# A change to a kernel

A Trainium2 kernel in raw Bass. Each change is traced through the code before it is run; then its result is given, and at the end why.

## The inputs

From the reference program:

~~~python
D_MODEL = 1024
BATCH = 1
SEQ = 256
DEPTH = 2
DEC_BATCH = 8
DEC_SEQ = 4
PAST_LEN = 2048
PAGE_SIZE = 128
N_MIXERS = 2
N_MLSTM_LAYERS = (DEPTH + 1) // 2
N_CMLP_LAYERS = DEPTH // 2
MLSTM_PROJ = 2
MLSTM_INNER = MLSTM_PROJ * D_MODEL
MLSTM_HEADS = 4
MLSTM_HEAD_DIM = MLSTM_INNER // MLSTM_HEADS
QKV_BLOCK = 4
N_QKV_BLOCKS = MLSTM_INNER // QKV_BLOCK
CONV_WIDTH = 4
MLSTM_CHUNK = 64
STAB_INIT = -1e30
CMLP_CHUNK = 128
CMLP_HIDDEN = 4 * D_MODEL
CMLP_HALF = CMLP_HIDDEN // 2
CMLP_GROUPS = 8
CMLP_GROUP_DIM = CMLP_HALF // CMLP_GROUPS
MOE_GROUPS = 4
MOE_EXPERTS_PER_GROUP = 8
MOE_TOP_GROUPS = 1
MOE_TOP_K = 2
MOE_HIDDEN = 512
kernel_name = 'mlstm_gmlp_hier_moe_decoder_step'
~~~

The reference program's inputs, by name, type and shape:

~~~text
x_prompt: float32 [1, 256, 1024]
x_sample: float32 [8, 4, 1024]
state_mlstm_C: float32 [1, 8, 4, 512, 512]
state_mlstm_n: float32 [1, 8, 4, 512]
state_mlstm_m: float32 [1, 8, 4]
state_mlstm_conv: float32 [1, 8, 3, 2048]
norm_mix: float32 [2, 1024]
norm_ffn: float32 [2, 1024]
norm_final: float32 [1024]
mlstm_w_up: float32 [1, 1024, 4096]
mlstm_conv_w: float32 [1, 4, 2048]
mlstm_conv_b: float32 [1, 2048]
mlstm_w_q: float32 [1, 512, 4, 4]
mlstm_w_k: float32 [1, 512, 4, 4]
mlstm_w_v: float32 [1, 512, 4, 4]
mlstm_w_ig: float32 [1, 6144, 4]
mlstm_b_ig: float32 [1, 4]
mlstm_w_fg: float32 [1, 6144, 4]
mlstm_b_fg: float32 [1, 4]
mlstm_skip: float32 [1, 2048]
mlstm_hn_w: float32 [1, 4, 512]
mlstm_w_down: float32 [1, 2048, 1024]
cmlp_w_in: float32 [1, 1024, 4096]
cmlp_b_in: float32 [1, 4096]
cmlp_ln_w: float32 [1, 2048]
cmlp_ln_b: float32 [1, 2048]
cmlp_w_s: float32 [1, 8, 128, 128]
cmlp_b_s: float32 [1, 8, 128]
cmlp_w_out: float32 [1, 2048, 1024]
cmlp_b_out: float32 [1, 1024]
moe_w_rg: float32 [2, 1024, 4]
moe_b_rg: float32 [2, 4]
moe_w_re: float32 [2, 4, 1024, 8]
moe_b_re: float32 [2, 4, 8]
moe_w_gate: float32 [2, 4, 8, 1024, 512]
moe_w_up: float32 [2, 4, 8, 1024, 512]
moe_w_down: float32 [2, 4, 8, 512, 1024]
~~~

## The kernel

This version passes the check below. Parts that the changes do not touch are left out, as marked.

~~~python
from contextlib import ExitStack
import concourse.bass as bass
from concourse import mybir
F32 = mybir.dt.float32
BF16 = mybir.dt.bfloat16
I32 = mybir.dt.int32
ALU = mybir.AluOpType
ACT = mybir.ActivationFunctionType
AX = mybir.AxisListType
P = 128
D = 1024
KD = D // P
NPROMPT = 256
NB = 8
SB = 4
NS = NB * SB
NT = NPROMPT + NS
TOK = [(0, 128), (128, 128), (256, NS)]
INNER = 2048
KI = INNER // P
H = 4
DH = INNER // H
MH = DH // P
XE = 3 + NPROMPT + NB * 7
XS = 3 + NPROMPT
KSCALE = DH ** -0.5
G = 4
EPG = 8
NE = G * EPG
F = 512
MF = F // P
CAP = 32
ROUNDS = NT // CAP
QUAD = 4 * CAP
QUADS = NE // 4
# ... lines 36 to 42 stand in the diff
RING = 6
NEG = -1.0e30
ZLAG = 9
UPD = [(5, 6, 1, 2)[n % 4] for n in range(28)] + [5, 6, 5, 6]
UPD_BEFORE = [max([m for m in range(n) if UPD[m] == UPD[n]], default=None) for n in range(32)]
SPREAD = (1, 2, 3, 0)
EARLIER = 1024.0
def build(nc, A, O):
    with ExitStack() as ctx:
        def sb(name, shape, dt=F32):
            return ctx.enter_context(nc.sbuf_tensor(name, shape, dt))
        sems = {}
        def s(name):
            if name not in sems:
                sems[name] = ctx.enter_context(nc.semaphore("s_" + name))
            return sems[name]
        def at(t, off, *dims):
            n = 1
            for d in dims:
                n *= d
            v = t[:, off:off + n]
            if len(dims) == 1:
                return v
            if len(dims) == 2:
                return v.rearrange("p (a b) -> p a b", b=dims[1])
            return v.rearrange("p (a b c) -> p a b c", b=dims[1], c=dims[2])
        B = [ctx.enter_context(nc.psum_tensor(f"bank{i}", [P, 512], F32)) for i in range(8)]
        xT = sb("xT", [P, KD, NT])
# ... lines 71 to 100 stand in the diff
        dden = small[:, 5:8]
        slotw = small[:, 8:20]
        mvsd = small[:, 20:32]
        gfold = small[:, 50:58]
# ... lines 105 to 127 stand in the diff
        snum = at(high, 1024, DH)
        wk8 = at(high, 2048, 512).bitcast(BF16).rearrange("p (a d) -> p a d", a=2)
        v8 = at(high, 2560, 512).bitcast(BF16).rearrange("p (a d) -> p a d", a=2)
        y16 = at(high, 3072, 512).bitcast(BF16).rearrange("p (a d) -> p a d", a=2)
        spread = at(high, 3584, 2, P)
        fold = at(high, 3840, NS)
        prod = at(high, 3872, 8)
        notp = at(high, 3880, 4)
        cvout = at(high, 0, INNER)
        vtok = at(high, 6144, 3, DH)
        wk = at(high, 7680, 3, DH)
# ... lines 139 to 143 left out
        qz = at(high, 10048, MH, NT)
        vtr = at(high, 10048, 2, NT)
        wqkv = at(high, 10048 + 576, 4, 48)
        nraw = at(high, 11200, 512)
        cst = at(high, 11200, 2, DH)
        iota = rows[:, 0:QUAD]
        iota32 = rows[:, 128:160]
        thr8 = rows[:, 160:168]
        place0 = rows[:, 168:170]
# ... lines 153 to 168 stand in the diff
        uT = at(arena, 4608, KI, NT)
        vT = at(arena, 0, KI, NT)
        lnwb = at(arena, 0, 2, INNER)
# ... lines 172 to 184 stand in the diff
        vec_rows = [("norm_mix", 16), ("norm_ffn", 16), ("norm_final", 8), ("mlstm_conv_w", 64), ("mlstm_conv_b", 16),
                    ("cmlp_b_out", 8), ("mlstm_skip", 16), ("mlstm_hn_w", 16), ("cmlp_b_in", 32)]
        c = 0
        for name, n in vec_rows:
            V[name] = c
            c += n
        def vec(name, k):
            return vecs[:, V[name] + k:V[name] + k + 1]
        NORM = [V["norm_mix"], V["norm_ffn"], V["norm_mix"] + 8, V["norm_ffn"] + 8, V["norm_final"]]
        place = {}
        count = [0] * RING
        for key, slots in (("up", [0, 1, 2, 0]), ("z", [2, 0, 1, 3]),
                           ("down", [4, 5, 3, 4]), ("in", [0, 1, 2, 3, 4, 5, 0, 1]), ("out", [2, 3, 4, 5])):
            for j, slot in enumerate(slots):
                count[slot] += 1
                place[key, j] = (slot, 16 * count[slot])
        def page(key, j):
            return ring[:, place[key, j][0], :]
        def landed(eng, key, j):
# ... lines 204 to 211 stand in the diff
            o = PAGE // 2 * (q % 2)
# ... lines 213 to 218 stand in the diff
            def load(key, j, src, dst=None):
                slot, _ = place[key, j]
                sp.dma_start(page(key, j) if dst is None else dst, src).then_inc(s(f"page_landed{slot}"), 16)
            w_up = A["mlstm_w_up"][0].rearrange("(k p) n -> p k n", p=P)
            w_dn = A["mlstm_w_down"][0].rearrange("(k p) n -> p k n", p=P)
            w_in = A["cmlp_w_in"][0].rearrange("(k p) n -> p k n", p=P)
            w_out = A["cmlp_w_out"][0].rearrange("(k p) n -> p k n", p=P)
# ... lines 226 to 229 left out
            def load_state(q):
                sp.dma_start(cview(q), state(A["state_mlstm_C"], q)).then_inc(s(f"c_landed{q % 6}"), 16)
            for j, (t0, n) in enumerate(TOK):
                src = A["x_prompt"][0, t0:t0 + n, :] if j < 2 else A["x_sample"].rearrange("b s n -> (b s) n")
                sp.dma_start(xtok[0:n, j, :], src).then_inc(s("x_landed"), 16)
            sp.dma_start(gpk[:], A["norm_ffn"].rearrange("i (p k) -> p i k", k=KD)).then_inc(s("gpk_landed"), 16)
            for name, n in vec_rows:
                c0 = V[name]
                half, r0 = (0, c0) if c0 < 128 else (1, c0 - 128)
                a = A[name]
                flat = a if len(a.shape) == 1 else a.rearrange({2: "a b -> (a b)", 3: "a b c -> (a b c)"}[len(a.shape)])
                sp.dma_start(raw_vec[r0:r0 + n, half, :], flat.rearrange("(r p) -> r p", p=P)) \
# ... lines 242 to 246 left out
            sp.wait_ge(s("xm_mm"), 4)
            load("up", 3, w_up[:, :, 1536:2048], k8(page("up", 3)))
            for q in range(6):
                sp.wait_ge(s("xm_mm"), 4 * (q // 2 + 2))
                load_state(q)
            for q in range(NB * H + 1):
                if q < NB * H:
                    sp.wait_ge(s("c_new"), MH * (q + 1))
                    sp.dma_start(state(O["C_s"], q), cview(q)).then_inc(s(f"c_stored{q % 2}"), 16)
                if q > 0:
                    r = q - 1
                    sp.wait_ge(s(f"c_stored{r % 2}"), 16 * (r // 2 + 1))
                    if r + 6 < NB * H:
                        load_state(r + 6)
                    elif r % 2 == 1:
                        load_z((r - 27) // 2)
            sp.wait_ge(s("num_mm"), 2 * H)
            for i in range(2):
                sp.wait_ge(s(f"cp_stored{i}"), 16 * 8)
            sp.wait_ge(s("cv_stored"), 32)
            load_z(3)
            for j in range(4):
                if j == 2:
                    sp.wait_ge(s("z_mm"), 16)
                elif j == 3:
                    sp.wait_ge(s("down_mm"), 2)
                load("down", j, w_dn[:, :, 256 * j:256 * j + 256], k16(page("down", j)))
            def experts(L, base):
                gate = A["moe_w_gate"].rearrange("i g e (p k) f -> (i g e) p k f", p=P)
# ... lines 276 to 311 stand in the diff
                load("in", j, w_in[:, :, c:c + 512], k8(page("in", j)))
                if j == 3:
                    sp.wait_ge(s("moe_add"), last * (2 * KD) + 2 * KD)
                    sp.dma_start(raw_ws, A["cmlp_w_s"][0].rearrange("g t s -> t g s")).then_inc(s("ws_landed"), 16)
                    sp.dma_start(bsb.rearrange("p g t -> p (g t)"),
                                 A["cmlp_b_s"].rearrange("o g t -> o (g t)").to_broadcast([P, CG * P])) \
                        .then_inc(s("bs_landed"), 16)
            for j in range(4):
                sp.wait_ge(s("in_mm"), 4 * (j + 3))
                load("out", j, w_out[:, :, 256 * j:256 * j + 256], k16(page("out", j)))
                if j == 1:
# ... lines 323 to 333 stand in the diff
            sp.wait_ge(s("y_ready"), 6)
            sp.dma_start(O["y_s"].rearrange("b s n -> (b s) n"), ytok[0:NS, 2, :]).then_inc(s("y_stored"), 16)
            sp.wait_ge(s("y_stored"), 48)
            sp.wait_ge(s("np_stored"), 16 * H)
        @block.gpsimd
        def _(pool):
            chain = [0]
            def link(ins):
                chain[0] += 1
                ins.then_inc(s("pool_chain"), 1)
                pool.wait_ge(s("pool_chain"), chain[0])
            def keep(t, pattern, base, mult, fill=0.0, op=ALU.is_ge):
                return pool.affine_select(out=t, in_=t, compare_op=op, fill=fill, base=base,
                                          pattern=pattern, channel_multiplier=mult)
            link(pool.memset(ident[:], 0.0))
            keep(ident[:], [[-1, P]], 0, 1, 1.0, ALU.not_equal).then_inc(s("consts"), 1)
            pool.memset(ones[:], 1.0).then_inc(s("consts"), 1)
# ... lines 351 to 358 stand in the diff
            pool.memset(eps5, 1e-5).then_inc(s("consts"), 1)
# ... lines 360 to 367 stand in the diff
                for i in range(4):
                    pool.tensor_tensor(
                        bd[:, n, :, :].rearrange("p m (n d) -> p m n d", d=4)[:, :, :, i],
                        wqkv[:, i, 16 * n:16 * n + 16].unsqueeze(2).to_broadcast([P, KI, 32]),
                        bmask[:].unsqueeze(1).to_broadcast([P, KI, 32]), ALU.mult).then_inc(s("bd"), 1)
            pool.wait_ge(s("gate_part"), KI)
            pool.wait_ge(s("bd"), 12)
            pool.memset(qz, 0.0).then_inc(s("qz_zero"), 1)
            n_in = A["state_mlstm_n"][0].rearrange("b h d -> h b d")
            n_out = O["n_s"][0].rearrange("b h d -> h b d")
            for h in range(2):
                pool.dma_start(nrow[:, h, :], n_in[h]).then_inc(s(f"n_landed{h}"), 16)
# ... lines 380 to 387 left out
            for h in range(H):
                pool.wait_ge(s("e_ready"), 3 * (h + 1))
                keep(ew[:, 0:128], [[1, P]], 0, -1).then_inc(s("e_masked"), 1)
                keep(ew[:, 256:384], [[1, P]], 0, -1).then_inc(s("e_masked"), 1)
                es = ew[0:NS, 384:416].rearrange("p (b t) -> p b t", t=SB)
                link(keep(es, [[SB, NB], [1, SB]], 0, -1))
                keep(es, [[-SB, NB], [0, SB]], 0, 1).then_inc(s("e_masked"), 1)
                pool.wait_ge(s("ns_out"), h + 1)
                pool.dma_start(n_out[h], nrow[:, h % 2, :]).then_inc(s(f"n_stored{h % 2}"), 16)
                if h + 2 < H:
                    pool.wait_ge(s(f"n_stored{h % 2}"), 16 * (h // 2 + 1))
                    pool.dma_start(nrow[:, h % 2, :], n_in[h + 2]).then_inc(s(f"n_landed{h % 2}"), 16)
            for i in range(2):
                pool.wait_ge(s(f"n_stored{i}"), 32)
            pool.wait_ge(s("m_stored"), 32)
            pool.wait_ge(s("gates_pe"), 2)
            pool.iota(iota, [[1, QUAD]], base=0, channel_multiplier=0,
# ... lines 405 to 412 left out
            keep(wsT, [[0, CG], [1, P]], 0, -1).then_inc(s("ws_masked"), 1)
# ... lines 414 to 417 left out
        def _(act):
            def get(dst, src):
                act.dma_start(dst, src, allow_slow_non_contiguous=True).then_inc(s("raw_landed"), 16)
            for n, name in enumerate(("mlstm_w_q", "mlstm_w_k", "mlstm_w_v")):
                get(raw_qkv[16 * n:16 * n + 16], A[name][0].rearrange("(m n) c d -> m (n c d)", m=KI))
            for n, name in enumerate(("mlstm_w_ig", "mlstm_w_fg")):
                get(raw_if[0:48, n, :], A[name][0].rearrange("(t p) h -> t (p h)", p=P))
            get(raw_re[0:64], A["moe_w_re"].rearrange("i g (k p) e -> (i g k) (p e)", p=P))
            get(raw_rg[0:16], A["moe_w_rg"].rearrange("i (k p) g -> (i k) (p g)", p=P))
            get(raw_conv[0:24], A["state_mlstm_conv"][0].rearrange("b c n -> (b c) n"))
            get(nraw[0:32], A["state_mlstm_n"][0].rearrange("b h d -> (b h) d"))
            get(m0[:], A["state_mlstm_m"][0].rearrange("b h -> h b"))
            get(gb[:, 0:1], A["mlstm_b_ig"].rearrange("o h -> h o"))
            get(gb[:, 1:2], A["mlstm_b_fg"].rearrange("o h -> h o"))
# ... lines 432 to 434 left out
            def norm(n):
                act.wait_ge(s("ss"), n // 2 + 1)
                act.activation(stdv, B[7][:, 0:NT], ACT.Sqrt, bias=eps6, scale=1.0 / D).then_inc(s("std"), 1)
            act.wait_ge(s("consts"), 6)
            norm(0)
            for m in range(KI + 1):
                if m < KI:
                    act.wait_ge(s("xm_mm"), m + 1)
                    act.activation(xe[:, m, 3:XS], B[m % 4][:, 0:NPROMPT], ACT.Copy).then_inc(s("xm_out"), 1)
# ... lines 444 to 446 left out
                    act.activation(xms[:, m, :], B[m % 4][:, NPROMPT:NT], ACT.Copy).then_inc(s("xm_out"), 1)
                if m > 0:
                    c = m - 1
                    act.wait_ge(s("conv"), c + 1)
                    act.activation(xc[:, c, 0:NPROMPT], ctmp[:, c % 2, 0:NPROMPT], ACT.Silu).then_inc(s("xc"), 1)
                    act.activation(xc[:, c, NPROMPT:NT].rearrange("p (b s) -> p b s", s=SB),
                                   sample_view(ctmp[:, c % 2, :])[:, :, 0:4], ACT.Silu).then_inc(s("xc"), 1)
# ... lines 454 to 462 left out
            act.wait_ge(s("consts"), 8)
# ... lines 464 to 467 left out
            act.activation(gt[0:4, 1, :], B[0][0:4, 0:NT], ACT.Identity, bias=gb[:, 0:1]).then_inc(s("gates_act"), 1)
            act.activation(gt[0:4, 2, :], B[1][0:4, 0:NT], ACT.Identity, bias=gb[:, 1:2]).then_inc(s("gates_act"), 1)
# ... lines 470 to 472 left out
            act.wait_ge(s("consts"), 2)
            act.activation(gt[0:4, 3, :], gt[0:4, 4, :], ACT.Ln, bias=ones[0:4, 0:1]).then_inc(s("gates_act"), 1)
            act.wait_ge(s("gates_pe"), 2)
            for j, (_, n) in enumerate(TOK):
                b = B[2][0:n, 128 * j:128 * j + 128]
                act.activation(tm[0:n, j, 0:4], b[:, 0:4], ACT.Copy).then_inc(s("tm"), 1)
                act.activation(tm[0:n, j, 4:8], b[:, 32:36], ACT.Exp, scale=-1.0).then_inc(s("tm"), 1)
                act.activation(tm[0:n, j, 8:12], b[:, 96:100], ACT.Exp).then_inc(s("tm"), 1)
            act.activation(decn[:], B[3][0:NB, 0:H], ACT.Exp).then_inc(s("tm"), 1)
            act.wait_ge(s("tm"), 10)
            for h in range(H):
                act.wait_ge(s("bc_mm"), h + 1)
                act.activation(decb[:, h, :], B[0][:, NT:NT + 8], ACT.Exp).then_inc(s("bc_exp"), 1)
                act.activation(ibc[:, h, :], B[0][:, NT + 8:NT + 8 + NS], ACT.Exp).then_inc(s("bc_exp"), 1)
# ... lines 487 to 490 left out
                act.activation(ew[:, 256:384], B[0][:, 128:256], ACT.Exp, scale=-1.0, bias=tm[:, 1, h:h + 1]) \
                    .then_inc(s("e_ready"), 1)
                act.activation(ew[0:NS, 384:416], B[0][0:NS, 256:288], ACT.Exp, scale=-1.0,
                               bias=tm[0:NS, 2, h:h + 1]).then_inc(s("e_ready"), 1)
# ... lines 495 to 497 left out
                for j, (_, n) in enumerate(TOK):
                    act.activation(vtok[0:n, j, :], B[4 + j][0:n, :], ACT.Copy).then_inc(s("vtok"), 1)
                for n in range(4):
# ... lines 501 to 503 left out
                    elif n >= 2:
                        act.wait_ge(s("parts"), 8 * h + 2 * (n - 1))
                    act.activation(y16[:, n % 2, :], B[SPREAD[n]][:, :], ACT.Copy).then_inc(s("y1"), 1)
                def prompt_state_out(i):
                    n = MH * h + i
# ... lines 509 to 520 left out
                if h > 0:
                    act.wait_ge(s("np_stored"), 16 * h)
                act.activation(nst[:], B[0][0:1, :], ACT.Copy).then_inc(s("np_out"), 1)
# ... lines 524 to 526 left out
                act.dma_start(O["n_p"][0, :, h, :], nst[:]).then_inc(s("np_stored"), 16)
                act.wait_ge(s("rden"), 2 * h + 1)
                for j in range(2):
                    act.activation(hhp[h][:, j, :], B[1 + j][:, :], ACT.Copy, scale=rden[:, j:j + 1]) \
# ... lines 531 to 534 left out
            for m in range(KI):
                act.wait_ge(s("z_mm"), m + 1)
                act.activation(zs[:, m, :], B[m % 4][:, 0:NT], ACT.Silu).then_inc(s("zs"), 1)
# ... lines 538 to 542 left out
            def moe(L, base):
# ... lines 544 to 547 left out
                    act.activation(hT[:, m, :], xT[:, m, :], ACT.Square).then_inc(s("sq"), 1)
                act.wait_ge(s("logits_mm"), L + 1)
                act.activation(lgT[64:65, :], B[7][64:65, 0:NT], ACT.Sqrt, bias=eps6[64:65], scale=1.0 / D) \
                    .then_inc(s("lgT"), 1)
                table_of(ACT.Exp)
                act.wait_ge(s("rs"), L + 1)
                for n in range(6):
# ... lines 555 to 561 stand in the diff
                act.activation(rt[:, 320:332], rt[:, 300:312], ACT.Exp).then_inc(s("router_act"), 1)
                act.activation(rt[:, 343:346], rt[:, 340:343], ACT.Exp).then_inc(s("router_act"), 1)
                def silu_gate(pair, j):
                    act.wait_ge(s("gu_mm"), pair + 1)
                    act.activation(sg[64:P, j, :].rearrange("c (k p) -> c k p", k=MF),
                                   B[j][0:64, :].rearrange("c (p k) -> c k p", k=MF), ACT.Silu).then_inc(s("sg"), 1)
                def outputs_out(quad):
                    act.wait_ge(s("y_mm"), quad * 2 + 2)
                    for c in range(2):
                        act.activation(ysb[:, c, :], B[4 + c][:, :], ACT.Copy).then_inc(s("y_out"), 1)
# ... lines 572 to 578 left out
                last = act.value_load(table[0:1, L:L + 1], min_val=TURNS - 1, max_val=ROUNDS * TURNS - 1)
                with act.Fori(1, last + 1) as b:
                    quad((b + base) * 2)
                    quad((b + base) * 2 + 1)
                return base + last
            last = moe(0, 0)
            table_of(ACT.Sqrt)
            for k in range(KD):
                act.wait_ge(s("moe_add"), last * (2 * KD) + (KD + k + 1))
# ... lines 588 to 593 left out
            for m in range(2 * KI):
                act.wait_ge(s("in_scaled"), m + 1)
                dst = vT[:, m, :] if m < KI else uT[:, m - KI, :]
                act.activation(dst, scaled[:, m % 2, :], ACT.Gelu_apprx_tanh,
                               bias=vec("cmlp_b_in", (m + KI) % (2 * KI))).then_inc(s("gelu"), 1)
                if m == KI + 3:
                    for j, (_, n) in enumerate(TOK):
                        act.wait_ge(s("mv"), 12 + j + 1)
                        act.activation(mvc[0:n, j, 1:2], mvc[0:n, j, 1:2], ACT.Sqrt, bias=eps5[0:n]) \
                            .then_inc(s("hsd"), 1)
            last = moe(1, last + 1)
            table_of(ACT.Sqrt)
            for k in range(KD):
                act.wait_ge(s("moe_add"), last * (2 * KD) + (KD + k + 1))
                act.activation(hT[:, k, :], xT[:, k, :], ACT.Square).then_inc(s("sq"), 1)
            act.wait_ge(s("ss"), 3)
            act.activation(lgT[64:65, :], B[7][64:65, 0:NT], ACT.Sqrt, bias=eps6[64:65], scale=1.0 / D) \
                .then_inc(s("lgT"), 1)
        @block.tensor
        def _(pe):
# ... lines 614 to 620 left out
            pe.wait_ge(s("consts"), 1)
# ... lines 622 to 630 left out
            tr(B[2][:, 128:192], raw_vec[0:64, 1, :], ident[0:64, 0:64]).then_inc(s("raw_tr"), 1)
            pe.wait_ge(s("consts"), 2)
# ... lines 633 to 676 left out
            def router_behind(L):
# ... lines 678 to 687 left out
                def after(m):
# ... lines 689 to 693 left out
            dense("up", 4, 4, 512, KD, lambda k: hT[:, k, :], "xm_mm", lambda m: pe.wait_ge(s("xm_out"), 3 * m + 3),
                  first=normed(0), after=lambda m: small_weights() if m == 0 else None)
# ... lines 696 to 706 left out
            for m in range(KI):
                pe.wait_ge(s("xc"), 2 * m + 2)
# ... lines 709 to 758 left out
            tr(B[3][0:NB, 0:H], catA[0:4, NT:NT + 8], ident[0:4, 0:4]).then_inc(s("gates_pe"), 1)
            pe.wait_ge(s("tm"), 10)
            pe.wait_ge(s("masks"), 2)
            for h in range(H):
# ... lines 763 to 789 left out
                def between(b):
# ... lines 791 to 798 left out
                    elif b in (3, 4):
                        pe.wait_ge(s("cp_out"), MH * h + b - 2)
                        prompt_state(b - 1, (0, 7)[b - 3])
                    elif b == 5:
                        pe.wait_ge(s("cp_out"), MH * h + 3)
# ... lines 804 to 806 left out
                    elif b == 6:
                        pe.wait_ge(s("cp_out"), MH * h + 4)
                        mm(B[7][0:NB, :], bmask[0:NS, 0:NB], wk[0:NS, 2, :], start=True, stop=True) \
                            .then_inc(s("ns_mm"), 1)
                    elif b == 7:
# ... lines 812 to 820 left out
                for b in range(NB):
                    q = NB * h + b
                    pe.wait_ge(s(f"c_landed{q % 6}"), 16 * (q // 6 + 1))
                    for i in range(MH):
                        mm(B[4][NS * i:NS * i + NS, :], qz[:, i, NS * b:NS * b + NS], cview(q)[:, i, :],
                           start=(b == 0), stop=(b == NB - 1), skip_group_check=True)
# ... lines 827 to 829 left out
                    for i in range(MH):
                        n = MH * b + i
# ... lines 832 to 839 left out
                for i in range(MH):
                    mm(B[3][0:NS, 2:3], ew[:, 32 * i:32 * i + 32], ones[:, 0:1], start=False, stop=(i == MH - 1))
# ... lines 842 to 845 left out
            pe.wait_ge(s("hh"), 3 * H)
            pe.wait_ge(s("c_new"), 32 * H)
            pe.wait_ge(s("np_out"), H)
            pe.wait_ge(s("ns_out"), H)
            def hidden(m):
                h, i = divmod(m, MH)
# ... lines 852 to 854 left out
                for j, (t0, n) in enumerate(TOK):
                    src = hhp[h][:, j, 128 * i:128 * i + 128] if j < 2 else hhs[h][0:NS, 128 * i:128 * i + 128]
                    ins = tr(B[4 + m % 2][:, t0:t0 + n], src, ident[0:n, 0:n])
                ins.then_inc(s("hn_tr"), 1)
            dense("z", 4, 4, 512, KD, lambda k: hT[:, k, :], "z_mm", lambda m: pe.wait_ge(s("zs"), m + 1),
                  after=lambda m: hidden(m - ZLAG) if m >= ZLAG else None)
            for m in range(KI - ZLAG, KI):
# ... lines 862 to 867 stand in the diff
                    ins = tr(B[6][0:t, 65 * j:65 * j + 65], lgT[0:65, t0:t0 + t], ident[0:65, 0:65])
                ins.then_inc(s("router_pe"), 1)
                for n in range(6):
                    c, j = divmod(n, 3)
                    t0, t = TOK[j]
# ... lines 873 to 880 stand in the diff
                    mm(B[7][:, 32 * j:32 * j + 32], beforeb[0:t, :], Mb[0:t, j, :], start=(j == 0), stop=True)
# ... lines 882 to 900 stand in the diff
                    for k in range(KD):
                        if k % 4 == 0:
                            pe.wait_ge(s("xq"), (q + L) * 2 + (k // 4 + 1))
                        for i in range(4):
                            e = 2 * j + i % 2
                            ins = mm(B[j][CAP * i:CAP * i + CAP, :], xq[h][:, k, CAP * e:CAP * e + CAP], w[i][:, k, :],
                                     start=(k == 0), stop=(k == KD - 1), skip_group_check=True)
                    ins.then_inc(s("gu_mm"), 1)
                def hidden(q, j):
                    pe.wait_ge(s("hx"), q * 2 + (j + 1))
                    for f in range(MF):
                        ins = mm(B[2][:, 256 * j + 64 * f:256 * j + 64 * f + 64], sg[64:P, j, 128 * f:128 * f + 128],
                                 ident[64:P, 64:P], start=True, stop=True)
                    ins.then_inc(s("ht_tr"), 1)
                def outputs(q, turn, h, j):
                    w = [landed_page(12 * h + 6 * j + 4 + e, turn) for e in range(2)]
# ... lines 917 to 919 left out
                    for f in range(MF):
                        for c in range(2):
                            for e in range(2):
                                r = (64 * (j ^ c)) + CAP * e
                                ins = mm(B[4 + c][r:r + CAP, :], hxT[:, j, 64 * f + CAP * e:64 * f + CAP * e + CAP],
                                         w[e][:, f, 512 * c:512 * c + 512], start=(f == 0), stop=(f == MF - 1),
                                         skip_group_check=True)
                    ins.then_inc(s("y_mm"), 1)
                def scatter(q, buf):
                    for m in range(KD):
                        if m % 4 == 0:
                            pe.wait_ge(s("wpair"), q * 2 + (m // 4 + 1))
# ... lines 932 to 934 left out
                        mm(B[SCATTER[m % 3]][:, 0:NT], ysb[:, m // 4, 128 * (m % 4):128 * (m % 4) + 128],
                           wpair[:, buf, m // 4, :], start=True, stop=True).then_inc(s("scatter_mm"), 1)
                def rows_of_tokens():
                    pe.wait_ge(s("placew"), L + 1)
                    for n in range(4):
                        if n == 3:
                            pe.wait_ge(s("tokrow"), 4 * L + 1)
                        for j, (t0, t) in enumerate(TOK):
                            ins = mm(B[TOKROW[n]][:, t0:t0 + t],
                                     placew[0:t, 3 * n + j:3 * n + j + 1].to_broadcast([t, P]),
                                     ident[0:t, 0:t], start=True, stop=True)
                        ins.then_inc(s("tokrow_mm"), 1)
                    pe.wait_ge(s("tokrow"), 4 * L + 4)
                def quad(q, turn, h, first=False):
                    gate_up(q, turn, h, 0)
                    if first:
# ... lines 951 to 954 left out
                    outputs(q, turn, h, 0)
                    if not first:
                        pe.wait_ge(s("moe_add"), q * KD)
                    gather(q + 1, 1 - h)
                    gate_up(q, turn, h, 1)
                    hidden(q, 1)
                    outputs(q, turn, h, 1)
                pe.wait_ge(s("xtk"), 6 * (L + 1))
# ... lines 963 to 966 left out
                last = pe.value_load(table[0:1, L:L + 1], min_val=TURNS - 1, max_val=ROUNDS * TURNS - 1)
                with pe.Fori(1, last + 1) as b:
                    turn = b + base
                    quad(turn * 2, turn, 0)
                    quad(turn * 2 + 1, turn, 1)
                last = base + last
                scatter(last * 2 + 1, 1)
                return last
            last = moe(0, 0)
            def mix(m):
                if m >= 4:
                    pe.wait_ge(s("mixed"), m - 3)
# ... lines 979 to 983 left out
            def behind(m):
                if m == 0:
                    pe.wait_ge(s("moe_add"), last * (2 * KD) + 2 * KD - 2)
# ... lines 987 to 1020 left out
            dense("in", 8, 4, 512, KD, lambda k: hT[:, k, :], "in_mm", lambda m: pe.wait_ge(s("in_scaled"), m + 1),
                  first=lambda k: pe.wait_ge(s("hg"), k + 1), after=behind)
            mix(KI - 1)
            pe.wait_ge(s("gelu"), 2 * KI)
            dense("out", 4, 2, 256, KI, lambda k: uT[:, k, :], "out_mm", lambda m: pe.wait_ge(s("out_add"), m + 1),
                  first=lambda k: pe.wait_ge(s("mixed"), k + 1), after=router_behind(1))
            last = moe(1, last + 1)
# ... lines 1028 to 1030 left out
            for m in range(KD):
                pe.wait_ge(s("moe_add"), last * (2 * KD) + (KD + m + 1))
# ... lines 1033 to 1039 left out
            pe.wait_ge(s("lgT"), 5)
# ... lines 1041 to 1044 left out
        def _(dve):
            chain = [0]
            def link(ins):
                chain[0] += 1
                ins.then_inc(s("dve_chain"), 1)
                dve.wait_ge(s("dve_chain"), chain[0])
# ... lines 1051 to 1076 left out
            dve.wait_ge(s("consts"), 5)
# ... lines 1078 to 1084 left out
            dve.wait_ge(s("consts"), 6)
# ... lines 1086 to 1088 left out
            for m in range(KI):
                dve.wait_ge(s("xm_out"), 3 * m + 3)
                if m >= 2:
                    dve.wait_ge(s("xc"), 2 * m - 2)
# ... lines 1093 to 1099 left out
            for m in range(KI):
                dve.wait_ge(s("qkv_mm"), m + 1)
                copy(kT[:, m, :], B[2 + m % 2][:, 0:NT]).then_inc(s("k_out"), 1)
            dve.wait_ge(s("xc"), 2 * KI)
            copy(cv27[:, :, 0:3], xe[:, :, NPROMPT:NPROMPT + 3]).then_inc(s("cv27"), 1)
            copy(cv27[:, :, 3:27].rearrange("p m (b c) -> p m b c", c=3), sample_view_all(xe, 4)).then_inc(s("cv27"), 1)
# ... lines 1106 to 1129 left out
            dve.wait_ge(s("consts"), 7)
# ... lines 1131 to 1136 left out
            tt(rows[96:100, NPROMPT:NT].rearrange(bs, s=SB), gt[0:4, 7, NPROMPT:NT].rearrange(bs, s=SB),
               Alast.unsqueeze(2).to_broadcast([4, NB, SB]), ALU.subtract).then_inc(s("gates_dve"), 1)
# ... lines 1139 to 1151 left out
            dve.wait_ge(s("tm"), 10)
            for h in range(H):
# ... lines 1154 to 1201 left out
                for b in range(NB):
                    for i in range(MH):
# ... lines 1204 to 1206 left out
                        stt(c, c, decb[:, h, b:b + 1], B[UPD[MH * b + i]][:, :], ALU.mult, ALU.add).then_inc(s("c_new"), 1)
# ... lines 1208 to 1223 left out
            dve.wait_ge(s("hh"), 3 * H)
            mean = rstd[:, 0:12]
            for h in range(H):
                for j, (_, n) in enumerate(TOK):
# ... lines 1228 to 1230 left out
                    copy(mvsd[0:n, c:c + 1], stdv[0:n, 2 * c + 1:2 * c + 2]).then_inc(s("mv"), 1)
# ... lines 1232 to 1238 left out
            for m in range(KI):
                dve.wait_ge(s("hn_tr"), m + 1)
                dve.wait_ge(s("zs"), m + 1)
                t = (stdv, rstd)[m % 2]
                if m < 2:
                    dve.wait_ge(s("hn"), 3 * H)
                else:
                    dve.wait_ge(s("y_mix"), m - 1)
# ... lines 1247 to 1249 left out
                tt(xc[:, m, :], t, zs[:, m, :], ALU.mult).then_inc(s("y_mix"), 1)
            link(dve.memset(lgT[32:64], 0.0))
            for m in range(KD):
                dve.wait_ge(s("down_mm"), m + 1)
                tt(xT[:, m, :], xT[:, m, :], B[m % 4][:, 0:NT], ALU.add).then_inc(s("down_add"), 1)
            def moe(L, base):
# ... lines 1256 to 1278 left out
                copy(lgT[0:36, :], B[7][0:36, 0:NT]).then_inc(s("lgT"), 1)
# ... lines 1280 to 1325 left out
                for j, (_, n) in enumerate(TOK):
                    link(ts(chosen(j, n, 0), iota[0:n], posq[0:n, j:j + 1], None, ALU.is_equal))
                    stt(chosen(j, n, 0), iota[0:n], posq[0:n, 3 + j:4 + j], chosen(j, n, 0), ALU.is_equal, ALU.add) \
                        .then_inc(s("sel"), 1)
# ... lines 1330 to 1346 left out
                def product(q, j):
                    dve.wait_ge(s("sg"), q * 2 + (j + 1))
                    v = sg[64:P, j, :].rearrange("c (k p) -> c k p", k=MF)
                    tt(v, v, B[j][64:P, :].rearrange("c (p k) -> c k p", k=MF), ALU.mult).then_inc(s("hx"), 1)
                def features(q, j):
                    dve.wait_ge(s("ht_tr"), q * 2 + (j + 1))
                    copy(hxT[:, j, :], B[2][:, 256 * j:256 * j + 256]).then_inc(s("ht"), 1)
                def choose(q, buf, step):
                    ts(posq, posq, float(QUAD), None, ALU.subtract).then_inc(s("dve_quad"), 1)
# ... lines 1356 to 1360 left out
                    for j, (_, n) in enumerate(TOK):
                        stt(chosen(j, n, buf), iota[0:n], posq[0:n, 3 + j:4 + j], chosen(j, n, buf),
                            ALU.is_equal, ALU.add).then_inc(s("sel"), 1)
                def row_weights(buf, step):
# ... lines 1365 to 1370 left out
                    for c in range(2):
                        tt(wpair[:, buf, c, :], wpair[:, buf, c, :], wpart[:, c, :], ALU.add).then_inc(s("wpair"), 1)
                    ts(slotid, slotid, float(QUAD), None, ALU.add).then_inc(s("dve_quad"), 1)
# ... lines 1374 to 1377 left out
                def quad(q, buf, first=False):
                    step = q * 9
                    product(q, 0)
                    if first:
                        for n in range(4):
                            dve.wait_ge(s("tokrow_mm"), 4 * L + n + 1)
                            copy(tokrow[:, n, :], B[TOKROW[n]][:, 0:NT]).then_inc(s("tokrow"), 1)
# ... lines 1385 to 1388 left out
                    if first:
                        dve.wait_ge(s("tokrow"), 4 * L + 4)
# ... lines 1391 to 1399 left out
                last = dve.value_load(table[0:1, L:L + 1], min_val=TURNS - 1, max_val=ROUNDS * TURNS - 1)
# ... lines 1401 to 1403 left out
                last = base + last
                add_outputs(last * 2 + 1)
                return last
            last = moe(0, 0)
            dve.wait_ge(s("consts"), 1)
# ... lines 1409 to 1412 left out
            def in_scaled(m):
# ... lines 1414 to 1416 left out
                tt(scaled[:, m % 2, :], B[m % 4][:, 0:NT], rstd, ALU.mult).then_inc(s("in_scaled"), 1)
# ... lines 1418 to 1422 left out
            def values(c):
                for j in range(3):
# ... lines 1425 to 1430 left out
                    if c == 3:
                        dve.bn_aggr(mvc[0:t, j, :], bnst[0:t, j, :]).then_inc(s("mv"), 1)
            def layer_norm(j):
# ... lines 1434 to 1439 left out
                tt(vtk[0:n, j, :], vtk[0:n, j, :], lnwb[0:n, 1, :], ALU.add).then_inc(s("v_norm"), 1)
# ... lines 1441 to 1447 left out
            def mixed(m):
# ... lines 1449 to 1455 left out
                tt(uT[:, m, :], uT[:, m, :], mixt, ALU.mult).then_inc(s("mixed"), 1)
                dve.wait_ge(s("mixed"), m + 1)
# ... lines 1458 to 1472 left out
            for m in range(KD):
                dve.wait_ge(s("out_mm"), m + 1)
# ... lines 1475 to 1483 left out
            for n in range(6):
                j, c = divmod(n, 2)
                t = TOK[j][1]
                stt(ytok[0:t, j, 512 * c:512 * c + 512], B[FINAL[j][c]][0:t, :], rs[0:t, j:j + 1],
                    gfinal[0:t, 512 * c:512 * c + 512], ALU.mult, ALU.mult).then_inc(s("y_ready"), 1)
def sample_view_all(xe, first=0):
# ... lines 1490 to 1514 left out
~~~

## The check

Each version is built for the chip and then run in the instruction-level simulator with its race detector on. The run must end, and the outputs must be finite and agree with the reference within bounds. A version can fail by a data race, a semaphore race, a deadlock, NaN or inf, wrong values, a read of memory that it has not written, or a refusal by the build. The simulator fills memory that was never written with NaN and refuses most reads of bytes that still belong to an earlier tile.

## Change 1, to the kernel above

~~~diff
--- before.py
+++ after.py
@@ -36,7 +36,12 @@
 TURNS = QUADS // 2
 SCATTER = (3, 6, 7)
 TOKROW = (3, 4, 5, 3)
-SLOT = (2, 3, 0, 1, 4, 5, 6, 7)
+SLOT = (2, 3, 0, 1, 8, 9, 4, 5, 6, 7)
+PAGES = 24
+PAGE_SLOT = [SLOT[n if n < 10 else n - 10 if n < 20 else n - 16] for n in range(PAGES)]
+PAGE_USES = [[n for n in range(PAGES) if PAGE_SLOT[n] == slot] for slot in range(10)]
+WORK = 9000
+HIGH = WORK + 10 * 4096
 FINAL = ((0, 1), (2, 4), (5, 3))
 CG = 8
 PAGE = 4096
@@ -71,30 +76,14 @@
         hT = sb("hT", [P, KD, NT])
         ident = sb("ident", [P, P])
         ones = sb("ones", [P, P])
-        before = sb("before", [P, P])
         beforeb = sb("beforeb", [P, P], BF16)
         onesb = sb("onesb", [P, P], BF16)
         gpk = sb("gpk", [P, 2, KD])
         bmask = sb("bmask", [P, 32])
         vecs = sb("vecs", [P, 192])
-        wif = sb("wif", [P, 48, 8])
         wr = sb("wr", [P, 2, KD, 36])
         rbias = sb("rbias", [P, 2, 36])
-        scratch = sb("scratch", [P, 2 * NT])
-        stdv, rstd = scratch[:, 0:NT], scratch[:, NT:2 * NT]
-        xms = at(scratch, 0, KI, NS)
-        nT = sb("nT", [P, MH, 32])
         rows = sb("rows", [P, NT])
-        catA = sb("catA", [4, NT + 8 + NS])
-        tm = sb("tm", [P, 3, 12])
-        decb = sb("decb", [P, H, NB])
-        ibc = sb("ibc", [P, H, NS])
-        decn = sb("decn", [NB, H])
-        m0 = sb("m0", [4, NB])
-        gb = sb("gb", [4, 2])
-        gfinal = sb("gfinal", [P, D])
-        nrow = gfinal[0:NB, :].rearrange("p (i d) -> p i d", i=2)
-        nst = sb("nst", [1, DH])
         small = sb("small", [P, 64])
         eps6, eps5 = small[:, 0:1], small[:, 1:2]
         rden = small[:, 2:5]
@@ -105,23 +94,40 @@
         placew = small[:, 38:50]
         lnst = small[:, 32:38]
         table = sb("table", [1, 8], I32)
-        arena = sb("arena", [P, 18864 + RING * PAGE + 3900])
-        ring = arena[:, 18864:18864 + RING * PAGE].rearrange("p (s f) -> p s f", f=PAGE)
-        pool8 = arena[:, 10672:10672 + 8 * PAGE].rearrange("p (s f) -> p s f", f=PAGE)
+        arena = sb("arena", [P, HIGH + 2 * NT])
+        ring0 = WORK + 2 * PAGE
+        ring = arena[:, ring0:ring0 + RING * PAGE].rearrange("p (s f) -> p s f", f=PAGE)
+        pool10 = arena[:, WORK:HIGH].rearrange("p (s f) -> p s f", f=PAGE)
+        after = ring0 + RING * PAGE
+        scratch = arena[:, HIGH:HIGH + 2 * NT]
+        stdv, rstd = scratch[:, 0:NT], scratch[:, NT:2 * NT]
+        xms = at(scratch, 0, KI, NS)
+        wif = at(arena, 14256, 48, 8)
+        nT = at(arena, 14640, MH, 32)
+        catA = arena[0:4, 14768:14768 + NT + 8 + NS]
+        tm = at(arena, 15096, 3, 12)
+        decb = at(arena, 15132, H, NB)
+        ibc = at(arena, 15164, H, NS)
+        decn = arena[0:NB, 15292:15292 + H]
+        m0 = arena[0:4, 15296:15296 + NB]
+        gb = arena[0:4, 15304:15306]
+        nst = arena[0:1, 15306:15306 + DH]
+        nrow = arena[0:NB, after + 4608:after + 4608 + 2 * DH].rearrange("p (i d) -> p i d", i=2)
+        gfinal = arena[:, ring0:ring0 + D]
         xe = at(arena, 0, KI, XE)
         xc = at(arena, 5040, KI, NT)
         qT = at(arena, 9648, KI, NT)
-        kT = at(arena, 14256, KI, NT)
-        hhp = [at(arena, 14256 + h * MH * NT, 2, DH) for h in range(H)]
+        kT = at(arena, after, KI, NT)
+        hhp = [at(arena, after + h * MH * NT, 2, DH) for h in range(H)]
         hhs = [at(arena, 9648 + h * MH * NT, DH) for h in range(H)]
         zs = at(arena, 0, KI, NT)
         xtok = at(arena, 9648, 3, D)
         raw_re = at(arena, 12720, 1024)
         raw_rg = at(arena, 13744, 512)
-        raw_if = at(arena, 14256, 2, 512)
-        raw_qkv = at(arena, 15280, 512)
-        raw_vec = at(arena, 15792, 2, P)
-        raw_conv = at(arena, 16048, INNER)
+        raw_if = at(arena, after, 2, 512)
+        raw_qkv = at(arena, after + 1024, 512)
+        raw_vec = at(arena, after + 1536, 2, P)
+        raw_conv = at(arena, after + 1792, INNER)
         high = ring[:, 3:6, :].rearrange("p a b -> p (a b)")
         bd = at(high, 0, 3, KI, P)
         z1 = at(high, 0, 2, DH)
@@ -153,16 +159,17 @@
         slotid = rows[:, 170:172]
         posq = rows[:, 172:178]
         rs = rows[:, 178:181]
-        xtk = at(arena, 0, 3, D)
-        sel = at(arena, 3072, 2, 3, QUAD)
-        tokrow = at(arena, 3840, 4, NT)
-        wpair = at(arena, 4992, 2, 2, NT)
-        wpart = at(arena, 6144, 2, NT)
-        ysb = at(arena, 6720, 2, F)
-        sg = at(arena, 7744, 2, F)
-        hxT = at(arena, 8768, 2, MF * 64)
-        rt = at(arena, 9280, 1392)
-        lgT = rt[:, 1104:1104 + NT]
+        lgT = at(arena, 0, NT)
+        xtk = at(arena, 288, 2, D)
+        sel = at(arena, 2336, 2, 3, QUAD)
+        tokrow = at(arena, 3104, 4, NT)
+        wpair = at(arena, 4256, 2, 2, NT)
+        ysb = at(arena, 5408, 2, F)
+        sg = at(arena, 6432, 2, F)
+        xts = arena[0:NS, 6432:6432 + D]
+        hxT = at(arena, 7456, 2, MF * 64)
+        rt = at(arena, 7968, 980)
+        wpart = at(rt, 0, 2, NT)
         Mb = rt[:, 0:48].bitcast(BF16).rearrange("p (j e) -> p j e", j=3)
         xq = [hT[:].rearrange("p k t -> p (k t)")[:, KD * QUAD * i:KD * QUAD * (i + 1)]
               .rearrange("p (k c) -> p k c", k=KD) for i in range(2)]
@@ -172,13 +179,14 @@
         vtk = at(arena, 9216, 3, INNER)
         raw_ws = at(arena, 9216, CG, P)
         wsT = at(arena, 15360, CG, P)
-        bsb = at(arena, 16384, CG, P)
-        wsS = at(arena, 17408, CG, NS)
-        rep = at(arena, 17664, 32)
-        mixt = at(arena, 17696, NT)
-        bnst = at(arena, 17984, 3, 4 * 6)
-        mvc = at(arena, 18056, 3, 2)
-        scaled = at(arena, 18064, 2, NT)
+        beside = HIGH - PAGE
+        bsb = at(arena, beside, CG, P)
+        wsS = at(arena, beside + 1024, CG, NS)
+        rep = at(arena, beside + 1280, 32)
+        mixt = at(arena, beside + 1312, NT)
+        bnst = at(arena, beside + 1600, 3, 4 * 6)
+        mvc = at(arena, beside + 1672, 3, 2)
+        scaled = at(arena, beside + 1680, 2, NT)
         sqx = at(arena, 0, KD, NT)
         ytok = at(arena, 0, 3, D)
         V = {}
@@ -204,8 +212,8 @@
             slot, n = place[key, j]
             eng.wait_ge(s(f"page_landed{slot}"), n)
         def expert_page(n):
-            slot = SLOT[n % 8]
-            return slot, pool8[:, slot, :].rearrange("p (k f) -> p k f", k=MF if n % 6 >= 4 else KD)
+            slot = PAGE_SLOT[n]
+            return slot, pool10[:, slot, :].rearrange("p (k f) -> p k f", k=MF if n % 6 >= 4 else KD)
         def state(t, q):
             return t[0, q % NB, q // NB].rearrange("(i p) v -> p i v", p=P)
         def cview(q):
@@ -213,6 +221,8 @@
             return ring[:, ((2 + q) % 6) // 2, o:o + PAGE // 2].rearrange("p (i v) -> p i v", v=DH)
         def sample_view(t):
             return t[:, XS:XE].rearrange("p (b x) -> p b x", x=7)
+        def rows_of(j):
+            return xtk[:, j, :] if j < 2 else xts
         block = ctx.enter_context(nc.Block())
         @block.sync
         def _(sp):
@@ -276,36 +286,43 @@
                 up = A["moe_w_up"].rearrange("i g e (p k) f -> (i g e) p k f", p=P)
                 down = A["moe_w_down"].rearrange("i g e (p k) n -> (i g e) p k n", p=P)
                 before = (("hn_tr", KI), ("hn_tr", KI), ("z_mm", 8), ("z_mm", 12), ("z_mm", 4), ("down_mm", 6),
-                          ("down_mm", 8), ("down_mm", 4)) if L == 0 else \
+                          ("down_mm", 8), ("down_mm", 4), ("hn_tr", KI), ("hn_tr", KI)) if L == 0 else \
                     (("mixed", KI), ("mixed", KI), ("in_mm", 28), ("in_mm", 32), ("out_mm", 2), ("out_mm", 4),
-                     ("out_mm", 6), ("out_mm", 8))
+                     ("out_mm", 6), ("out_mm", 8), ("mixed", KI), ("mixed", KI))
                 def load_page(n, turn, expert, first=False):
                     slot, dst = expert_page(n)
-                    pair, i = divmod(n - 8, 6)
-                    if first and n < 8:
+                    uses = PAGE_USES[slot]
+                    k = uses.index(n)
+                    pair, i = divmod(uses[k - 1] - (PAGES if k == 0 else 0), 6)
+                    if first and k == 0:
                         sp.wait_ge(s(before[slot][0]), before[slot][1])
                         if L == 1 and slot < 2:
                             sp.wait_ge(s("v_stored"), 16)
+                        if L == 0 and slot < 2:
+                            sp.wait_ge(s("np_stored"), 16 * H)
+                        if L == 0 and slot == 9:
+                            for j in range(2):
+                                sp.wait_ge(s(f"n_stored{j}"), 32)
                     else:
                         sp.wait_ge(s("gu_mm" if i < 4 else "y_mm"), (base + turn) * 4 + (pair + 1))
                     src = (gate, gate, up, up, down, down)[n % 6]
                     row = expert + (L * NE + n // 6 * 2 + n % 2)
                     sp.dma_start(dst, src[bass.ds(row, 1)].rearrange("a p k f -> p (a k) f")) \
                         .then_inc(s(f"expert_landed{slot}"), 16)
-                for n in range(24):
+                for n in range(PAGES):
                     load_page(n, 0, 0, first=True)
                 sp.wait_ge(s("table"), L + 1)
                 last = sp.value_load(table[0:1, L:L + 1], min_val=TURNS - 1, max_val=ROUNDS * TURNS - 1)
                 with sp.Fori(1, last + 1) as b:
-                    for n in range(24):
+                    for n in range(PAGES):
                         load_page(n, b, (b % TURNS) * 8)
                 return base + last
             last = experts(0, 0)
             for j in range(8):
-                if j in (2, 3):
-                    sp.wait_ge(s("gu_mm"), last * 4 + 4)
+                if j < 4:
+                    sp.wait_ge(s("gu_mm"), last * 4 + (3 if j < 2 else 4))
                 elif j < 6:
-                    sp.wait_ge(s("y_mm"), last * 4 + (3 if j < 2 else 4))
+                    sp.wait_ge(s("y_mm"), last * 4 + 4)
                 else:
                     sp.wait_ge(s("in_mm"), 4 * (j - 5))
                 c = 512 * ((j + 4) % 8)
@@ -323,11 +340,10 @@
                     sp.wait_ge(s("vtok_mm"), 12)
                     for n, name in enumerate(("cmlp_ln_w", "cmlp_ln_b")):
                         sp.dma_start(lnwb[:, n, :], A[name].to_broadcast([P, INNER])).then_inc(s("ln_landed"), 16)
-            for i in range(2):
-                sp.wait_ge(s(f"n_stored{i}"), 32)
-            sp.dma_start(gfinal[:], A["norm_final"].rearrange("(o d) -> o d", o=1).to_broadcast([P, D])) \
+            last = experts(1, last + 1)
+            sp.wait_ge(s("gu_mm"), last * 4 + 3)
+            sp.dma_start(gfinal, A["norm_final"].rearrange("(o d) -> o d", o=1).to_broadcast([P, D])) \
                 .then_inc(s("gf_landed"), 16)
-            experts(1, last + 1)
             for j in range(2):
                 sp.wait_ge(s("y_ready"), 2 * j + 2)
                 sp.dma_start(O["y_p"][0, P * j:P * j + P, :], ytok[:, j, :]).then_inc(s("y_stored"), 16)
@@ -351,8 +367,8 @@
             link(pool.memset(bmask[:], 1.0))
             link(keep(bmask[:], [[-4, 32]], 0, 1))
             keep(bmask[:], [[4, 32]], 3, -1).then_inc(s("consts"), 1)
-            link(pool.memset(before[:], 1.0))
-            keep(before[:], [[1, P]], -1, -1).then_inc(s("consts"), 1)
+            link(pool.memset(beforeb[:], 1.0))
+            keep(beforeb[:], [[1, P]], -1, -1).then_inc(s("consts"), 1)
             pool.memset(xe[:, :, 0:3], 0.0).then_inc(s("consts"), 1)
             link(pool.memset(small[:], 0.0))
             link(pool.memset(eps6, 1e-6))
@@ -360,8 +376,6 @@
             pool.memset(rows[:], 0.0).then_inc(s("consts"), 1)
             pool.memset(gt[0:96, 0, :], 0.0).then_inc(s("consts"), 1)
             pool.memset(onesb[:], 1.0).then_inc(s("consts"), 1)
-            link(pool.memset(beforeb[:], 1.0))
-            keep(beforeb[:], [[1, P]], -1, -1).then_inc(s("consts"), 1)
             pool.wait_ge(s("consts"), 3)
             pool.wait_ge(s("raw_out"), 2)
             for n in range(3):
@@ -555,7 +569,7 @@
                     c, j = divmod(n, 3)
                     t = TOK[j][1]
                     act.wait_ge(s("xt_tr"), 6 * L + n + 1)
-                    act.activation(xtk[0:t, j, :].rearrange("t (k p) -> t k p", k=KD)[:, :, 64 * c:64 * c + 64],
+                    act.activation(rows_of(j).rearrange("t (k p) -> t k p", k=KD)[:, :, 64 * c:64 * c + 64],
                                    B[n][0:t, :].rearrange("t (p k) -> t k p", k=KD), ACT.Copy, scale=rs[0:t, j:j + 1]) \
                         .then_inc(s("xtk"), 1)
                 act.wait_ge(s("router_dve"), 2 * L + 2)
@@ -862,6 +876,9 @@
                 hidden(m)
             dense("down", 4, 2, 256, KI, lambda k: xc[:, k, :], "down_mm", lambda m: pe.wait_ge(s("down_add"), m + 1),
                   first=lambda k: pe.wait_ge(s("y_mix"), k + 1), after=router_behind(0))
+            def keep_busy(bank, n):
+                for _ in range(n):
+                    mm(B[bank][:, :], onesb[:], onesb[:, 0:1].to_broadcast([P, 512]), start=True, stop=True)
             def moe(L, base):
                 pe.wait_ge(s("lgT"), 2 * L + 2)
                 for j, (t0, t) in enumerate(TOK):
@@ -873,8 +890,9 @@
                     for i in range(4):
                         ins = tr(B[n][0:t, 128 * i:128 * i + 128], xT[:, 4 * c + i, t0:t0 + t], ident[:])
                     ins.then_inc(s("xt_tr"), 1)
+                pe.wait_ge(s("consts"), 9)
+                keep_busy(7, 13)
                 pe.wait_ge(s("router_dve"), 2 * L + 1)
-                pe.wait_ge(s("consts"), 10)
                 for j, (_, t) in enumerate(TOK):
                     for i in range(j):
                         mm(B[7][:, 32 * j:32 * j + 32], onesb[:], Mb[:, i, :], start=(i == 0), stop=False)
@@ -882,19 +900,20 @@
                 for j, (_, t) in enumerate(TOK):
                     ins = mm(B[7][:, 96:128], onesb[0:t, :], Mb[0:t, j, :], start=(j == 0), stop=(j == 2))
                 ins.then_inc(s("router_pe"), 1)
+                keep_busy(6, 9)
                 def gather(q, buf):
                     for k in range(KD):
                         for j, (_, t) in enumerate(TOK):
                             if k == 0:
                                 pe.wait_ge(s("sel"), (q + L) * 3 + (j + 1))
                             ins = mm(B[6 + k // 4][:, QUAD * (k % 4):QUAD * (k % 4) + QUAD],
-                                     xtk[0:t, j, 128 * k:128 * k + 128], sel[0:t, buf, j, :],
+                                     rows_of(j)[:, 128 * k:128 * k + 128], sel[0:t, buf, j, :],
                                      start=(j == 0), stop=(j == 2))
                         if k % 4 == 3:
                             ins.then_inc(s("gather_mm"), 1)
                 def landed_page(n, turn):
                     slot, w = expert_page(n)
-                    pe.wait_ge(s(f"expert_landed{slot}"), turn * 48 + 16 * (n // 8 + 1))
+                    pe.wait_ge(s(f"expert_landed{slot}"), turn * (16 * len(PAGE_USES[slot])) + 16 * (PAGE_USES[slot].index(n) + 1))
                     return w
                 def gate_up(q, turn, h, j):
                     w = [landed_page(12 * h + 6 * j + i, turn) for i in range(4)]
~~~

### Trace

1. The hunks, in order.
 - Constants: `SLOT` grows to ten entries; `PAGE_SLOT`, `PAGE_USES`, `WORK = 9000` and `HIGH = WORK + 10 * 4096` are new.
 - Allocations: `before`, `wif`, `scratch`, `nT`, `catA`, `tm`, `gfinal`, `nst` and others leave their own tensors, and most become views of `arena`.
 - Layout: `ring` moves to `ring0`, `pool10` covers `WORK` to `HIGH`, `kT`, `hhp` and the raw loads move to `after`.
 - MoE work buffers: `lgT` at 0, `xtk` at 288 with two blocks, `xts` over `sg`, `rt` at 7968, `wpart` inside `rt`.
 - Mixer 2 buffers move to `beside`.
 - `expert_page`, `rows_of`, `load_page` and `before`: slots, waits and reuse.
 - "in" page waits are changed; the `gfinal` load moves after `experts(1, ...)`.
 - Pool: `before` is dropped and `beforeb` takes its place; the later `beforeb` block goes.
 - ACT and PE: `rows_of`; `keep_busy` on banks 7 and 6; `consts` goes from 10 to 9; `landed_page` counts.

2. Space. `HIGH` = 9000 + 40960 = 49960, and the arena is 50536 floats = 202144 bytes. The other tensors: `xT` and `hT` 18432, `ident` and `ones` 1024, `beforeb` and `onesb` 512, `gpk` 64, `bmask` 128, `vecs` 768, `wr` 2304, `rbias` 288, `rows` 1152, `small` 256, `table` 32. That is 24960, so 227104 in all. The version before had an arena of 189360 plus 38120, which is 227480 bytes, and it built. The new total is smaller.

3. Slot map. Slot 0 is 9000 to 13096, slot 1 is 13096 to 17192, slots 2 to 7 are the ring at 17192 to 41768, slot 8 is 41768 to 45864, slot 9 is 45864 to 49960. `wif` to `nst` occupy 14256 to 15818, beyond `qT` (9648 to 14256) and inside slot 1. `kT` and `hhp` end at 46376, and `nrow` occupies 46376 to 47400, inside slot 9. `scratch` lies above the pool.

4. Reuse counts. Pages 20 to 23 map to `SLOT[4..7]` = 8, 9, 4, 5. Slot 8 then has pages 4, 14, 20, and slot 2 has pages 0, 10. For slot 2 in a later turn, k = 0 gives 10 - 24 = -14, and divmod by 6 is (-3, 4). The wait is `y_mm` at `(base + turn) * 4 - 2`, which is the earlier turn's second pair. Page 10 is a down page of pair 1, so this agrees. `landed_page` for slot 8 page 20 waits `turn * 48 + 48`, which also agrees.

5. `consts`. The `beforeb` pair takes the place of the `before` pair, so counts 5 to 8 keep their order; the end count falls by one to 9, matching `pe.wait_ge(s("consts"), 9)`. It is given before the first read of `beforeb`.

6. `keep_busy(7, 13)` follows `pe.wait_ge(s("lgT"), 2 * L + 2)`, behind which both readers of bank 7, the DVE copy `lgT[0:36]` and the ACT Sqrt, stand. `keep_busy(6, 9)` follows the wait on `router_dve`; the reader of bank 6 is in lines left out. Later users of bank 7 overwrite with `start`.

7. The first fill of slot 0 in layer 0. Which pages go there? `PAGE_SLOT[2]` = 0. Its waits are `before[0]` = `("hn_tr", KI)` and `np_stored`. In front of it on SP stand page 0 (slot 2, `z_mm` 8) and page 1 (slot 3, `z_mm` 12), and before those the "down" loads, of which j = 3 waits `down_mm` 2. So page 2 may issue once `down_mm` is 2.

8. What lies at 9000 then? `xc = at(arena, 5040, KI, NT)` is 16 * 288 = 4608 floats, ending at 9648. Block k starts at 5040 + 288k: block 13 is 8784 to 9072, block 14 is 9072 to 9360, block 15 is 9360 to 9648. Slot 0 therefore covers part of block 13 and all of blocks 14 and 15. The old pool began at 10672, above `xc`, so only `hhs` mattered there and `hn_tr` was the right wait.

9. Is `xc` still in use at `down_mm` 2? `dense("down", 4, 2, 256, KI, lambda k: xc[:, k, :], ...)` gives each of its eight outputs a sum over k = 0 to 15. At `down_mm` 2, outputs m = 2 to 7 remain, and each reads blocks 13 to 15. `hn_tr` 16 is reached before the last `y_mix`, so before the down sums can end; `np_stored` belongs to the mLSTM heads. Neither orders the DMA behind m = 2 to 7. The page-2 DMA writes all 4096 floats of the slot.

10. Could another wait stand in the way? Pages 7, 8 and 9 (slots 5, 6, 7) wait `down_mm` 6, 8 and 4 or their like, but they come after page 2 in the loop `for n in range(PAGES)`. Per the Trainium skill's DMA page, the ordering available to a kernel author is the completion semaphore, and queue order gives none. Nothing closes this.

11. Layer 1 has the same shape. `uT = at(arena, 4608, KI, NT)` ends at 9216, and block 15 is 8928 to 9216, overlapping slot 0 by 216 floats. The wait for slot 0 is `("mixed", KI)` and `v_stored`, yet the "out" products read `uT[:, 15, :]` for every m up to 7, until `out_mm` 8. This one is open too.

12. The low buffers. `rt` ends at 7968 + 980 = 8948, below 9000. It lies over `xc`, but its writers follow the router logits, which need the finished `xT` after all of the down sums. `lgT` at 0 lies on `zs[0]`; its memset follows the last `y_mix` on DVE, and DVE waits `y_mix` m - 1 within the loop, so the reader of `zs[0]` is done. `xts` shares `sg`: its gather reads against the later `sg` writes rest partly on left-out lines.

13. Weighing. Space, slot counts and `consts` agree. Page 2's write of 9000 to 13096 against the PE reads of `xc` blocks 13 to 15 has no ordering edge, and the same slot meets `uT` in layer 1. On a fast schedule the values would be wrong as well, but the race detector needs only the missing order, and this occurs in the first MoE prefetch. The forecast is a data race between an expert-page DMA and the "down" matmuls.

Verdict before the run: it fails with a data race (chance of passing: 5 in 100).

### Result

The version failed with a data race.

~~~text
RaceCondition: Single-core race (core 0)
READ(arena) without proper synchronization with prior op WRITE(arena) that updates s_expert_landed0 to 16, but this READ only waited on s_expert_landed0 >= 0. The prior op is SDMA packets on HWDGE queue of SP (qSPDynamicHW) engines 0,1,2,3,4,5,6,7,8,9,10,11,12,13,14,15 (#91 on engine 0).
Prior Instruction I-224 :  SP DMACopy wait:S[s_np_stored]>=64 out=[dt.float32@arena_set+9000:[[50536, 128], [1, 4096]]] in=[dt.float32@in_moe_w_up_set:[[4096, 128], [1, 4096]]] queue=qSPDynamicHW mode=Copy oob_is_err=True cce_op=AluOpType.bypass single_packet=False ant_dge_precooked=True  update:S[s_expert_landed0]+=16
Current Instruction I-3138 :  PE Matmult out=[dt.float32@bank2_set:[[512, 128], [1, 288]]] in=[dt.float32@arena_set+8784:[[50536, 128], [1, 288]], dt.float32@arena_set+41000:[[50536, 128], [1, 128]]] start_tensor_calc=False stop_tensor_calc=False tile_size=(128, 128) tile_position=(0, 0) 
~~~

## Trying a fix

Steps 7 to 9 and 11 hold: page 2's DMA (I-224, 9000) meets I-3138's `xc` block 13 (8784). Slot 0 must wait `down_mm` 8 and `out_mm` 8. Same slip: "in" pages 2 and 3 overwrite slots 4 and 5, whose pages 22 and 23 need `y_mm`, not `gu_mm`.

~~~diff
--- before.py
+++ after.py
@@ -286,7 +286,7 @@
                 up = A["moe_w_up"].rearrange("i g e (p k) f -> (i g e) p k f", p=P)
                 down = A["moe_w_down"].rearrange("i g e (p k) n -> (i g e) p k n", p=P)
-                before = (("hn_tr", KI), ("hn_tr", KI), ("z_mm", 8), ("z_mm", 12), ("z_mm", 4), ("down_mm", 6),
+                before = (("down_mm", 8), ("hn_tr", KI), ("z_mm", 8), ("z_mm", 12), ("z_mm", 4), ("down_mm", 6),
                           ("down_mm", 8), ("down_mm", 4), ("hn_tr", KI), ("hn_tr", KI)) if L == 0 else \
-                    (("mixed", KI), ("mixed", KI), ("in_mm", 28), ("in_mm", 32), ("out_mm", 2), ("out_mm", 4),
+                    (("out_mm", 8), ("mixed", KI), ("in_mm", 28), ("in_mm", 32), ("out_mm", 2), ("out_mm", 4),
                      ("out_mm", 6), ("out_mm", 8), ("mixed", KI), ("mixed", KI))
                 def load_page(n, turn, expert, first=False):
@@ -320,6 +320,6 @@
             last = experts(0, 0)
             for j in range(8):
-                if j < 4:
-                    sp.wait_ge(s("gu_mm"), last * 4 + (3 if j < 2 else 4))
+                if j < 2:
+                    sp.wait_ge(s("gu_mm"), last * 4 + 3)
                 elif j < 6:
                     sp.wait_ge(s("y_mm"), last * 4 + 4)
~~~

The last down and out sums now precede slot 0's first write in each layer, and they also follow the transposes and mixing that the old waits covered. All "down" and "out" loads stand before the expert loads, so no cycle arises. "in" pages 2 to 5 now wait for the last expert products. Space and counts stay unchanged. The remaining risk is a second fault in the moved buffers, whose users are partly left out. Chance of passing: 77 in 100.

The patched version passed the check.

The run confirms that the patched version passes (not run on a chip). It cures the `xc` race, since the last sum still reads blocks 13 to 15. The `out_mm` and "in" hunks were not tested alone. Since SP issues in order, pages 2 to 7 in layer 0 and pages 2 to 8 in layer 1 can no longer be issued before the last "down" or "out" sum; issuing page 2 after page 9 would keep part of that overlap (not tried).

## Why change 1 failed

A page's first write must follow the last earlier access to every byte that its slot covers. `hn_tr` and `np_stored` count no "down" product, and each of the eight sums reads all of `xc`. Formerly `pool8` began at 10672, above `xc`.

On a chip the values could be wrong: the Trainium skill's overview says engines run independently and unsynced access to the same memory is a real hazard, so the products may take expert weights as activations (not run).

The trace in hindsight. The forecast was right. Steps 7 and 9 decided it, and step 9's "outputs m = 2 to 7 remain" predicts the reported m = 2 read. Step 3 gives 46376 as the end of both `kT` and `hhp`; `hhp[3]` ends at 46248, which changes nothing. Step 8's "so only `hhs` mattered" is false, and the try wrongly says that steps 7 to 9 hold: old slot 0 ran from 10672 to 14768, and `hhp[0]` began at 14256, so it mattered too; `hn_tr` covered both. The result settles the `xc` race. Step 11's second fault is not in the message, which stops at the first; by the code it is real, and the patched version orders it with `out_mm` 8. Step 1 lists the changed "in" waits, but no step recounts them: `gu_mm` at `last * 4 + 4` comes before the last `outputs` reads pages 22 and 23 from slots 4 and 5. Only the try found this, and no run showed it. Step 1's "the raw loads move to `after`" is too broad: `raw_re` and `raw_rg` stay. Step 10's "queue order gives none" is too broad as well: within one ring a later packet's write comes after an earlier packet's read, though that orders no matmul. Step 6 on bank 6 rested on left-out lines. Step 12 left `xts` partly open; it has partitions 0 to 31, and every printed use of `sg` is on partitions 64 to 127, so no printed use of `sg` meets it.

To carry over. When a prefetch pool moves to a lower base address, recompute which live buffers each slot now covers and check that the slot's first load is ordered after the last access to every one of them, by its own wait, by one that its issuing engine has already passed, or by a count that can only come later.
